# A change to a kernel

A Trainium2 kernel in raw Bass. Each change is traced through the code before it is run; then its result is given, and at the end why.

## The inputs

From the reference program:

~~~python
D_MODEL = 2048
BATCH = 1
SEQ = 256
DEPTH = 1
MEM_LEN = 256
EPS = 1e-6
DN_HEADS = 8
DN_DK = 128
DN_DV = 128
DN_CONV = 4
DN_CHUNK = 64
SWA_HEADS = 8
SWA_KV_HEADS = 2
SWA_DH = 64
WINDOW = 128
SB_HEADS = 4
SB_DH = 128
SB_BLOCK = 128
X_HEADS = 4
X_DH = 128
D_FF = 4096
FFN_CONV = 3
N_BRANCH = 3
DN_QK_WIDTH = DN_HEADS * DN_DK
DN_WIDTH = DN_HEADS * DN_DV
SWA_WIDTH = SWA_HEADS * SWA_DH
SWA_KV_WIDTH = SWA_KV_HEADS * SWA_DH
SB_WIDTH = SB_HEADS * SB_DH
X_WIDTH = X_HEADS * X_DH
IN_SIZES = (2 * DN_QK_WIDTH + DN_WIDTH, DN_WIDTH, DN_HEADS, DN_HEADS, SWA_WIDTH, 2 * SWA_KV_WIDTH, 3 * SB_WIDTH, N_BRANCH * D_MODEL)
IN_COLS = sum(IN_SIZES)
N_MIXERS = 3
N_HEADS = 16
HEAD_DIM = D_MODEL // N_HEADS
D_FF_2 = 4 * D_MODEL
CONV_WIDTH = 31
MOBA_BLOCK = 256
MOBA_TOPK = 3
MOBA_Q_CHUNK = 16
FOX_Q_BLOCK = 128
NORM_EPS = 1e-6
NEG_INF = -1e30
LAYER_MIXERS = tuple(i % N_MIXERS for i in range(DEPTH))
N_CONV = LAYER_MIXERS.count(0)
N_MOBA = LAYER_MIXERS.count(1)
def setup_inputs(seed=0):
    out = dict(first_inputs(seed))
    for name, value in second_inputs(seed + 1).items():
        if name != "x":
            out[name + "_2"] = value
    return out
def setup_inputs(seed=0):
    import zlib
    import numpy as np
    out = dict(_drawn_inputs(seed))
    spreads = {}
    factors = {'norm_mix': 3.388,
     'dn_norm': 8.0,
     'swa_sinks': 29.897,
     'norm_xattn': 8.0,
     'norm_mem': 8.0,
     'norm_ffn': 3.843,
     'norm1_g_2': 4.765,
     'norm2_g_2': 3.184,
     'conv_b_in_2': 4.668,
     'conv_ln_g_2': 4.112,
     'conv_ln_b_2': 4.734,
     'conv_b_out_2': 3.021,
     'conv_dw_b_2': 7.448}
    for name, (base, spread) in spreads.items():
        noise = np.random.default_rng([zlib.crc32(name.encode()), seed]).standard_normal(out[name].shape)
        drawn = base * np.exp(spread * noise) if base else spread * noise
        out[name] = jnp.asarray(drawn.astype(out[name].dtype))
    for name, factor in factors.items():
        out[name] = (out[name] * factor).astype(out[name].dtype)
    return out
~~~

## The kernel

This version passes the check below. Parts that the changes do not touch are left out, as marked.

~~~python
from contextlib import ExitStack, contextmanager
import concourse.bass as bass
from concourse import mybir
ALU = mybir.AluOpType
ACT = mybir.ActivationFunctionType
F32 = mybir.dt.float32
F32R = mybir.dt.float32r
AX_X = mybir.AxisListType.X
P = 128
T = 256
TT = T // P
D = 2048
KT = D // P
CH = 512
UK = 2
SLOTS = 4
EPS = 1e-6
FAR = 1e30
DN_H, DK = 8, 128
# ... lines 20 to 29 left out
CV_B = KT // CV_C
CV_WHOLE = (0, 4)
# ... lines 32 to 36 left out
GROUP = 4
# ... lines 38 to 44 left out
MOD = 6 * D
MOD_W = 1536
MOD_B = MOD_W // P
MOD_G = MOD // MOD_W
def at(base, *loops):
    for register, step in loops:
        base = register * step + base
    return base
# ... lines 53 to 61 left out
    def spot(self, name, c, *loops):
        u, ch, sizes = self.start[name]
        return Spot(self, u + sum(sizes[:c]), ch + c, sizes[c], loops)
    def is_whole(self, u):
        first, chunks, size, which = self.whole
        return first <= u < first + chunks * size and (u - first) % size in which
    def whole_ahead(self, u):
        first, chunks, size, which = self.whole
# ... lines 70 to 73 left out
        self.plan, self.unit, self.chunk, self.size = plan, unit, chunk, size
        self.loops = loops
        self.pair = chunk % 2
# ... lines 77 to 90 left out
class Own:
    def __init__(self, eng, sem):
        self.eng, self.sem, self.n, self.loops = eng, sem, 0, []
    def step(self, ins):
        ins.then_inc(self.sem, 1)
        self.n += 1
        return self.n
    def wait(self, n=None):
        self.eng.wait_ge(self.sem, at(self.n if n is None else n, *self.loops))
    @contextmanager
    def loop(self, times, steps, first=0):
        with self.eng.Fori(first, times) as i:
            start = self.n
            self.n -= first * steps
            self.loops.append((i, steps))
            yield i
            assert self.n - start == (1 - first) * steps, (self.n - start, steps)
            self.loops.pop()
        self.n = start + (times - first) * steps
# ... lines 110 to 125 left out
def build_program(nc, x, mem, w_in, dn_conv, dn_a_log, dn_dt_bias, dn_norm, norm_mix, swa_sinks, w_br_dn, w_br_swa,
# ... lines 127 to 142 left out
    FFN_U, FFN_C = 96, 12
# ... lines 144 to 154 left out
    spot = plan.spot
# ... lines 156 to 177 left out
    with ExitStack() as ctx:
        def sb(name, shape, dt=F32, scope=ctx):
            return scope.enter_context(nc.sbuf_tensor(name, shape, dt))
        def sem(name):
            return ctx.enter_context(nc.semaphore(name))
# ... lines 183 to 207 left out
        y_hi = sb("y_hi", [P, KT, T], F32R)
        y_lo = sb("y_lo", [P, KT, T], F32R)
        ident = sb("ident", [P, P])
        ones = sb("ones", [P, P])
# ... lines 212 to 215 left out
        twice = sb("twice", [P, 2, P])
        dist = sb("dist", [P, 2 * P])
        par = sb("par", [P, n_par])
# ... lines 219 to 224 stand in the diff
        a_exp = sb("a_exp", [2 * DN_H, 1])
        gb_nat = sb("gb_nat", [P, 64])
        g_sum = sb("g_sum", [2 * DN_H, T])
        beta = sb("beta", [2 * DN_H, T])
# ... lines 229 to 256 left out
        mods = ctx.enter_context(ExitStack())
        mod_raw = sb("mod_raw", [P, 2, MOD_W], scope=mods)
        mod_acc = sb("mod_acc", [P, MOD_W], scope=mods)
# ... lines 260 to 291 left out
        with ExitStack() as s:
            pad2 = sb("pad2", [P, 4, FF_TAPS - 1 + T], scope=s)
            ff_g = sb("ff_g", [P, 4, T], scope=s)
            ff_v = sb("ff_v", [P, 4, T], scope=s)
# ... lines 296 to 314 left out
        sums = ctx.enter_context(nc.psum_tensor("sums", [P, 2, 2, CH], F32))
        small = ctx.enter_context(nc.psum_tensor("small", [P, 4, CH], F32))
# ... lines 317 to 341 left out
        norm_gained = sem("norm_gained")
# ... lines 343 to 399 left out
        merged = sem("merged")
# ... lines 401 to 405 left out
        ff_split = sem("ff_split")
        mod_loaded = [sem(f"mod_loaded{i}") for i in range(2)]
        mod_used = sem("mod_used")
        mod_clear = sem("mod_clear")
        mod_summed = sem("mod_summed")
        mod_kept = sem("mod_kept")
# ... lines 412 to 465 left out
        def load_chunk(sp, s, w, row, column, width=CH):
# ... lines 467 to 479 left out
        def round_units(act, s, first, last, beside=None):
# ... lines 481 to 489 left out
        def rest_units(dve, s, first, last, between=None, times=0, beside=None):
            for k in range(first, last):
                if not s.whole(k):
                    dve.wait_ge(hi_ready, s.rounds(k + 1))
                    dve.tensor_tensor(w_lo[:, s.slot(k), :], raw[:, s.slot(k), :], w_hi[:, s.slot(k), :].bitcast(F32),
                                      ALU.subtract).then_inc(lo_ready, 1)
                n, of = k - first, last - first
                for j in range(n * times // of, (n + 1) * times // of):
                    between(j)
                if beside is not None:
                    beside.unit()
        def ahead(s, last=False):
            return SLOTS, s.size + (0 if last else SLOTS)
        def multiply(pe, s, a_hi, a_lo, turned, width=CH, k0=0, before=None, beside=None, to=None):
            if s.chunk >= 2:
                pe.wait_ge(bank_read[s.pair], s.reads())
            n = UK * CH // width
            for k in range(s.size):
                if before is not None:
                    before(k * n, (k + 1) * n)
                whole = s.whole(k)
                if whole:
                    pe.wait_ge(raw_loaded[s.slot(k)], s.loads(k))
                    halves_loaded(pe, s, k)
                else:
                    pe.wait_ge(lo_ready, s.rounds(k + 1))
                hi = (raw if whole else w_hi)[:, s.slot(k), :].rearrange("p (t n) -> p t n", n=width)
                lo = w_lo[:, s.slot(k), :].rearrange("p (t n) -> p t n", n=width)
                for t in range(n):
                    kt = k * n + t
                    end = kt == s.size * n - 1
                    for b in range(width // P) if turned else range(TT):
                        if turned:
                            o = sums[:, s.pair, b // 2, (b % 2) * T:(b % 2 + 1) * T]
                            wh, wl = hi[:, t, b * P:(b + 1) * P], lo[:, t, b * P:(b + 1) * P]
                            ah, al = a_hi[:, k0 + kt, :], a_lo[:, k0 + kt, :]
                            first = kt == 0 and b % 2 == 0
                            steps = [(wh, x_whole[:, kt, 0, :])] if whole else [(wh, ah), (wh, al), (wl, ah)]
                        else:
                            o = sums[:, s.pair, b, 0:width] if to is None else to[:, b, 0:width]
                            ah, al = a_hi[:, k0 + kt, b * P:(b + 1) * P], a_lo[:, k0 + kt, b * P:(b + 1) * P]
                            first = kt == 0
                            steps = [(ah, hi[:, t, :]), (ah, lo[:, t, :]), (al, hi[:, t, :])]
                        for i, (l, r) in enumerate(steps):
                            mm = pe.matmul(o, l, r, start=first and i == 0, stop=end and i + 1 == len(steps), skip_group_check=True)
                mm.then_inc(unit_used, 1)
                if beside is not None:
                    beside.unit()
        def four(bank):
            if bank == 0:
                return sums[:, :, :, :].rearrange("p a b n -> p (a b) n")
            return small[:, :, :]
        def down_sums(i, m):
            return four(i)[:, 2 * m:2 * m + 2, :]
        def multiply_two(pe, s, bank, before=None):
            pe.wait_ge(bank_read[s.pair], s.reads())
            to = four(bank)
            for k in range(s.size):
                if before is not None:
                    before(k * UK, (k + 1) * UK)
                pe.wait_ge(lo_ready, s.rounds(k + 1))
                for t in range(UK):
                    kt = k * UK + t
                    both = x_two[:, kt, :, :].rearrange("p a t -> p (a t)")
                    for b in range(CH // P):
                        c = slice(t * CH + b * P, t * CH + (b + 1) * P)
                        pe.matmul(to[:, b, :], w_hi[:, s.slot(k), c], both, start=kt == 0, stop=False,
                                  skip_group_check=True)
                        mm = pe.matmul(to[:, b, 0:T], w_lo[:, s.slot(k), c], x_two[:, kt, 0, :], start=False,
                                       stop=kt == KT - 1, skip_group_check=True)
                mm.then_inc(unit_used, 1)
# ... lines 561 to 575 left out
        NG = KT // 2
# ... lines 577 to 612 left out
        def split_channels(dve, own, n, v, a_hi, a_lo, first=0, last=NG):
# ... lines 614 to 629 left out
            def before(tile, end):
                turn_rows(pe, n, tmp, min(tile // 2 + 4, NG), min(end // 2 + 4, NG))
                pe.wait_ge(norm_split, NG * n + end // 2)
# ... lines 633 to 635 left out
        NF_FFN, NF_CONV, NF_MLP = range(3)
# ... lines 637 to 698 left out
        def nf_hi_act(act, u, shift, s, k):
            for g in range(NG):
# ... lines 701 to 705 left out
                else:
                    for kt in (2 * g, 2 * g + 1):
                        to = x_whole[:, kt, 0, :] if u == NF_CONV and g in CV_WHOLE else x_hi[:, kt, :]
                        ins = act.activation(to, nf_x[:, kt, :], ACT.Identity, bias=shift(kt))
                ins.then_inc(nf_hi, 1)
        def nf_split_dve(dve, u, shift, s, k):
            def scaled(g):
                dve.wait_ge(nf_gained, 8 * u + g + 1)
                v = nf_x[:, 2 * g:2 * g + 2, :]
                dve.tensor_tensor(v, v, small[:, 0:1, 0:T].to_broadcast([P, 2, T]), ALU.mult).then_inc(nf_scaled, 1)
            dve.wait_ge(nf_wide, u + 1)
            scaled(0)
            for g in range(NG):
# ... lines 719 to 722 left out
                dve.wait_ge(nf_hi, NG * u + g + 1)
# ... lines 724 to 733 left out
        def normed_ready(pe, u, g):
            if u == NF_CONV and g in CV_WHOLE:
                pe.wait_ge(nf_hi, NG * u + g + 1)
# ... lines 737 to 742 left out
        def mem_norm_pe(pe):
            yield 10
            pe.wait_ge(mod_kept, 4)
# ... lines 746 to 759 left out
        def mem_norm_dve(dve, own):
# ... lines 761 to 765 left out
            yield 3
            for g in range(NG):
                split_channels(dve, own, 1, mem_v, x_hi, x_lo, g, g + 1)
# ... lines 769 to 776 stand in the diff
                turn_rows(pe, 2, norm_x2, g, g + 2)
                yield 1
        def cross_norm_act(act):
            added(act, spot("mix_out", 0, (1, 16, 2)), spot("mix_out", 1, (1, 16, 2)))
# ... lines 781 to 784 left out
            for g in range(0, NG, 2):
                norm_act(act, 2, norm_v2, lambda kt: parm("xattn", kt), None, g, g + 2)
                yield 1
        def cross_norm_dve(dve, own):
            rms_mean_dve(dve, 2)
            yield 1
# ... lines 791 to 797 stand in the diff
                split_channels(dve, own, 2, norm_v2, y_hi, y_lo, g, g + 2)
                yield 1
        def cross_soft_pe(pe):
# ... lines 801 to 823 left out
        def soft_max_dve(dve, own, n, s_t, keys, sink):
            st = stat_w[:, n, :, :]
            own.step(dve.tensor_reduce(st[:, 0, :], s_t[:, :, 0:keys], AX_X, ALU.max))
            own.wait()
            if sink is not None:
                own.step(dve.tensor_tensor(st[:, 0, :], st[:, 0, :], sink[:, :], ALU.max))
                own.wait()
                dve.tensor_tensor(st[:, 1, :], sink[:, :], st[:, 0, :], ALU.subtract)
            dve.tensor_scalar(st[:, 2, :], st[:, 0, :], -1.0, None, ALU.mult).then_inc(soft_max, 1)
        def soft_exp_act(act, n, s_t, keys, sink, src=None):
# ... lines 834 to 841 left out
        def soft_prob_dve(dve, own, n, s_t, keys, sink):
            st = stat_w[:, n, :, :]
            dve.wait_ge(soft_exp, n + 1)
            if sink is not None:
                own.step(dve.tensor_tensor(st[:, 3, :], st[:, 3, :], st[:, 1, :], ALU.add))
                own.wait()
            own.step(dve.reciprocal(st[:, 3, :], st[:, 3, :]))
            own.wait()
            dve.tensor_tensor(s_t[:, :, 0:keys], s_t[:, :, 0:keys],
                              st[:, 3, :].unsqueeze(2).to_broadcast([P, 8, keys]), ALU.mult).then_inc(soft_prob, 1)
# ... lines 852 to 904 left out
        def attention_pe(pe):
# ... lines 906 to 933 left out
            for b in range(ST_H):
                pe.matmul(small[:, b, 0:T], st_k[:, b, 0:P], st_q[:, b, :], start=True, stop=True, skip_group_check=True)
                ins = pe.matmul(small[:, b, T:T + P], st_k[:, b, P:T], st_q[:, b, P:T], start=True, stop=True,
                                skip_group_check=True)
# ... lines 938 to 940 left out
            for b in range(ST_H):
                pe.matmul(small[:, b, 0:3 * P], later[:, :], st_e[:, b, :], start=True, stop=False, skip_group_check=True)
                ins = pe.matmul(small[:, b, P:T], ones[:, :], st_e[:, b, T:T + P], start=False, stop=True,
                                skip_group_check=True)
# ... lines 945 to 947 left out
            for b in range(ST_H):
                o = small[:, b // 2, (b % 2) * T:(b % 2 + 1) * T]
                pe.matmul(o, st_v[:, 0, b * P:(b + 1) * P], st_z[:, b, 0:T], start=True, stop=False, skip_group_check=True)
                ins = pe.matmul(o[:, P:T], st_v[:, 1, b * P:(b + 1) * P], st_z[:, b, T:T + P], start=False, stop=True,
                                skip_group_check=True)
# ... lines 953 to 959 left out
        def attention_act(act, own):
# ... lines 961 to 977 left out
            own.wait()
# ... lines 979 to 994 left out
        def attention_dve(dve, own):
# ... lines 996 to 1014 left out
            own.wait()
# ... lines 1016 to 1019 left out
            dve.scalar_tensor_tensor(out=st_e[:, :, :], in0=st_z[:, :, :], scalar=0.0, in1=st_e[:, :, :],
                                     op0=ALU.max, op1=ALU.add).then_inc(st_cost, 1)
            yield 3
            dve.wait_ge(st_summed, 1)
            dve.tensor_tensor(st_z[:, :, :], st_z[:, :, :], small[:, :, 0:3 * P], ALU.subtract).then_inc(st_arg, 1)
            yield 4
            heads_split(dve, own, 3, heads_o[:, :, :], 12)
        def heads_split(dve, own, n, o, first, count=4):
# ... lines 1028 to 1030 left out
            own.wait()
            dve.tensor_tensor(y_lo[:, y, :], o, y_hi[:, y, :].bitcast(F32), ALU.subtract).then_inc(y_split, 1)
        def mod_unit(dve, m, kt, *loops):
            dve.wait_ge(mod_loaded[m % 2], at(16 * (m // 2 + 1), *[(r, 8 * n) for r, n in loops]))
            dve.wait_ge(mod_clear, at(m // 16 + 1, *[(r, n // 16) for r, n in loops]))
            if m > 0:
                dve.wait_ge(mod_used, at(m, *loops))
            c = cond[:, kt:kt + 1] if isinstance(kt, int) else cond[:, bass.ds(kt, 1)]
            dve.scalar_tensor_tensor(out=mod_acc[:, :], in0=mod_raw[:, m % 2, :], scalar=c, in1=mod_acc[:, :],
# ... lines 1040 to 1057 stand in the diff
        def multiply_kv(pe, s, beside):
            pe.wait_ge(bank_read[s.pair], s.reads())
            width = 2 * P
            n = UK * CH // width
            for u in range(s.size):
# ... lines 1063 to 1065 left out
                for t in range(n):
                    kt = u * n + t
                    end = kt == s.size * n - 1
                    wh, wl = hi[:, t, 0:P], lo[:, t, 0:P]
                    for i, (l, r) in enumerate(((wh, x_hi[:, kt, :]), (wh, x_lo[:, kt, :]), (wl, x_hi[:, kt, :]))):
                        pe.matmul(sums[:, s.pair, 0, 0:T], l, r, start=kt == 0 and i == 0, stop=end and i == 2,
                                  skip_group_check=True)
# ... lines 1073 to 1084 left out
        def gates_pe(pe):
            yield 4
            pe.wait_ge(nf_scaled, NG * (NF_CONV + 1))
# ... lines 1088 to 1131 left out
        def two_banks(b):
            return small[:, b:b + 2, :].rearrange("p a n -> p (a n)")
        def by_head(t):
            return t.rearrange("p (b t) -> p b t", b=GROUP)
# ... lines 1136 to 1225 left out
        def delta_dve(dve, own, g):
# ... lines 1227 to 1334 left out
            own.wait()
            own.step(dve.tensor_tensor(w_x, w_x, z_t[:, :, :].rearrange("p b t -> p (b t)"), ALU.mult))
            own.wait()
            y = slice(GROUP * g, GROUP * (g + 1))
            own.step(dve.tensor_copy(y_hi[:, y, :], by_head(w_x)))
            own.wait()
            dve.tensor_tensor(y_lo[:, y, :], by_head(w_x), y_hi[:, y, :].bitcast(F32), ALU.subtract).then_inc(y_split, 1)
        def delta_pe(pe, g):
# ... lines 1343 to 1347 left out
            def halves(bank, lhs, rhs):
                for m in range(MATS):
                    c = slice(HALF * m, HALF * (m + 1))
                    both = [pe.matmul(small[rows_of(d), bank + d, c], lhs[rows_of(d), c], rhs[rows_of(d), c], start=m == 0,
                                      stop=True, skip_group_check=True) for d in range(2)]
# ... lines 1353 to 1355 left out
                pe.wait_ge(ab_kept, 1)
            for i in range(4):
                ins = pe.matmul(small[:, i, :], ones[:, :], w_sq[:, i * CH:(i + 1) * CH], start=True, stop=True)
# ... lines 1359 to 1369 stand in the diff
                for b in range(GROUP):
                    k = qkv[:, GROUP + b, c * P:(c + 1) * P]
                    ins = pe.matmul(small[:, bank, b * P:(b + 1) * P], k, qkv[:, other + b, c * P:(c + 1) * P],
                                    start=b == 0, stop=True, skip_group_check=True)
# ... lines 1374 to 1415 left out
            for m in range(MATS):
                c = slice(HALF * m, HALF * (m + 1))
                ins = pe.matmul(small[HALF:, 1, c], corner(lows, 0, 1)[:, m, :], x_c[0:HALF, c], start=m == 0, stop=True,
                                skip_group_check=True)
# ... lines 1420 to 1423 left out
            for m in range(MATS):
                c = slice(HALF * m, HALF * (m + 1))
                ins = pe.matmul(small[0:HALF, 2, c], prod_c[HALF:, c], corner(w_xt, 1, 1)[:, m, :], start=m == 0, stop=True,
                                skip_group_check=True)
# ... lines 1428 to 1467 left out
        def taps_pe(pe):
            pe.wait_ge(glu_done, CV_B * CV_C)
            pe.wait_ge(cv_added, CV_B * (LAST - 1))
            for b in range(CV_B):
                for t in range(PE_TAPS_LAST):
# ... lines 1473 to 1475 left out
                    pe.matmul(small[:, 2 + LAST % 2, b * T:(b + 1) * T], tap_diag[:, m % RING, :], pad30[:, LAST % 2, b, j:j + T],
                              start=b == 0 and t == 0, stop=t == PE_TAPS_LAST - 1,
                              skip_group_check=True).then_inc(cv_diag_used, 1)
# ... lines 1479 to 1529 left out
        def taps_join(dve, c):
# ... lines 1531 to 1533 left out
            dve.tensor_tensor(o, dve_sums(c).rearrange("p (b t) -> p b t", t=T), o, ALU.add).then_inc(cv_added, CV_B)
        def taps_join_last(dve, own):
# ... lines 1536 to 1539 left out
            own.wait()
            dve.wait_ge(cv_diag_used, CV_B * PE_TAPS_LAST)
            pe_sums = small[:, 2 + LAST % 2, :].rearrange("p (b t) -> p b t", t=T)
            dve.tensor_tensor(o, pe_sums, o, ALU.add).then_inc(cv_added, CV_B)
# ... lines 1544 to 1558 left out
        def sums_pe(pe, c):
            shifted_ready(pe, c)
            for b in range(CV_B):
                ins = pe.matmul(small[:, 0, 0:T], ones[:, :], cv[:, CV_B * c + b, :], start=c == 0 and b == 0,
                                stop=c == CV_C - 1 and b == CV_B - 1, skip_group_check=True)
            ins.then_inc(ln_summed, 1)
            pe.wait_ge(ln_square, c + 1)
            for b in range(CV_B):
                ins = pe.matmul(small[:, 1, 0:T], ones[:, :], cv_sq[:, b, :], start=c == 0 and b == 0,
                                stop=c == CV_C - 1 and b == CV_B - 1, skip_group_check=True)
            ins.then_inc(ln_squared, 1)
        IDENT_MADE = 3
# ... lines 1571 to 1576 stand in the diff
        def _(sp):
            for j, group in enumerate(groups):
                r = 0
                for _, a in group:
                    sp.dma_start(rows_in[r:r + a.shape[0], j, :], a).then_inc(par_loaded, 16)
                    r += a.shape[0]
            sp.dma_start(sinks[:, :], swa_sinks.to_broadcast([P, WIN_H])).then_inc(vec_loaded, 16)
            sp.wait_ge(const_made, 1)
            sp.dma_start(dt_b[0:DN_H, :], dn_dt_bias.rearrange("a n -> n a")).then_inc(vec_loaded, 16)
            sp.dma_start(a_log[0:DN_H, :], dn_a_log.rearrange("a n -> n a")).then_inc(vec_loaded, 16)
# ... lines 1587 to 1633 left out
        def _(pool):
# ... lines 1635 to 1669 left out
            def load_mod(q, kt, slot):
                row = kt * P if isinstance(kt, int) else bass.ds(kt * P, P)
                src = mod_w_2[0][row if not isinstance(row, int) else slice(row, row + P), bass.ds(q * MOD_W, MOD_W)]
                pool.dma_start(mod_raw[:, slot, :], src).then_inc(mod_loaded[slot], 16)
            for j in range(2):
                pool.dma_start(mod_raw[:, j, :], mod_w_2[0][j * P:(j + 1) * P, 0:MOD_W]).then_inc(mod_loaded[j], 16)
            with pool.Fori(1, KT // 2) as v:
                for j in range(2):
                    pool.wait_ge(mod_used, v * 2 + (j - 1))
                    load_mod(0, v * 2 + j, j)
            with pool.Fori(1, MOD_G) as q:
                with pool.Fori(0, KT // 2) as v:
                    for j in range(2):
                        pool.wait_ge(mod_used, at(j - 1, (q, KT), (v, 2)))
                        load_mod(q, v * 2 + j, j)
            pool.wait_ge(y_split, 6)
            pool.dma_start(final_b[:, :], norm_final.rearrange("(a n) -> a n", a=1).to_broadcast([P, D])).then_inc(wide_loaded, 16)
            pool.wait_ge(ff_split, 8)
            pool.wait_ge(mod_kept, MOD_G)
            pool.dma_start(bias_b[:, :], conv_b_out_2.to_broadcast([P, D])).then_inc(bias_loaded, 16)
            for c in range(CV_C):
                pooled(pool, c)
        @block.scalar
        def _(act):
            own = Own(act, act_own)
            def finished(s, more=0):
                act.wait_ge(unit_used, s.units(s.size))
# ... lines 1697 to 1762 left out
            def merge(i, beside):
# ... lines 1764 to 1946 left out
        def _(dve):
# ... lines 1948 to 1950 left out
            def add_sums(s, column, src=None):
                finished(s)
                src = sums[:, s.pair, :, :] if src is None else src
# ... lines 1954 to 1996 left out
            def split_merged(c, n):
                dve.wait_ge(merge_hi, n)
                dve.tensor_tensor(m_lo[:, c, :], turned_merged, m_hi[:, c, :].bitcast(F32), ALU.subtract).then_inc(merged, 1)
            def merge(i, beside):
# ... lines 2001 to 2007 left out
                for m, units in enumerate((5, 5, 4, 2, 0, 0)):
# ... lines 2009 to 2011 left out
                    end = s.size + SLOTS - (1 if m >= 3 else 0)
# ... lines 2013 to 2020 left out
                    dve.tensor_tensor(gates[:, m - 3, :, :], sums[:, s.pair, :, :], gates[:, m - 3, :, :],
                                      ALU.mult).then_inc(bank_read[s.pair], 1)
                    dve.wait_ge(bank_read[s.pair], s.reads(1))
                    if m == 4:
                        own.step(dve.tensor_tensor(gates[:, 0, :, :], gates[:, 0, :, :], gates[:, 1, :, :], ALU.add))
                        own.wait()
# ... lines 2027 to 2036 stand in the diff
            beside = Beside(mem_norm_dve(dve, own))
            kt = 0
            for c, units in enumerate((5, 5, 4, 2)):
                s = spot("mix_out", c % 2, (c // 2, 16, 2))
                def between(j):
                    mod_unit(dve, 4 * KT + kt + j, kt + j)
                    if c == 0 and j == 1:
                        split_merged(slice(12, 16), 4)
                rest_units(dve, s, *ahead(s), between, units, beside)
                add_sums(s, c * CH)
                kt += units
            beside.rest()
            s = spot("mem_k", 0)
            beside = Beside(cross_norm_dve(dve, own))
# ... lines 2051 to 2060 stand in the diff
            for m in range(4):
                s = spot("cross_out", m)
# ... lines 2063 to 2073 stand in the diff
                dve.wait_ge(ff_cross, at(m + 1, (f, 8), (i, 2)))
                dve.tensor_tensor(pad2[:, :, FF_TAPS - 1:], main_half(m), pad2[:, :, FF_TAPS - 1:],
                                  ALU.add).then_inc(bank_read[s.pair], 1)
                dve.wait_ge(bank_read[s.pair], s.reads(1))
                dve.wait_ge(ff_newest, at(m + 1, (f, 8), (i, 2)))
                base = TAPS_DN + FF_STEPS * m
                for j in range(FF_TAPS - 1):
                    for b in range(4):
                        o, u = to[:, b, :], pad2[:, b, j:j + T]
                        w = parm_at("ffn_conv", at(2 * FF // P * j + FF // P * m + b, (f, KT), (i, 4)))
                        if j > 0:
# ... lines 2085 to 2102 stand in the diff
                    dve.wait_ge(tap_done, at(TAPS_DN + 2 * FF_STEPS, (f, 8 * FF_STEPS), (i, 2 * FF_STEPS)))
# ... lines 2104 to 2116 stand in the diff
                    own.wait()
# ... lines 2118 to 2124 stand in the diff
                    if f == 1:
                        dve.wait_ge(wide_loaded, 16)
                        for t in range(TT):
                            dve.wait_ge(nf_squared, NF_SQUARES[NF_CONV] + 2 * TT * c + t + 1)
# ... lines 2129 to 2135 left out
            own.wait()
# ... lines 2137 to 2146 left out
            def shifted(c):
# ... lines 2148 to 2150 left out
                dve.tensor_tensor(o, o, ln_m[:, 0:1, :].to_broadcast([P, CV_B, T]), ALU.add).then_inc(ln_shifted, 1)
# ... lines 2152 to 2168 left out
            own.wait()
            dve.wait_ge(ln_squared, CV_C)
            dve.scalar_tensor_tensor(out=ln_m[:, 2, :], in0=small[:, 1, 0:T], scalar=1.0 / D, in1=ln_m[:, 2, :],
                                     op0=ALU.mult, op1=ALU.subtract).then_inc(ln_var, 1)
            def centred(j):
                o = cv[:, CV_B * j:CV_B * (j + 1), :]
                dve.tensor_tensor(o, o, ln_m[:, 1:2, :].to_broadcast([P, CV_B, T]), ALU.subtract).then_inc(ln_centred, 1)
            def normed(j):
                o = cv[:, CV_B * j:CV_B * (j + 1), :]
                dve.wait_ge(ln_centred, j + 1)
                dve.tensor_tensor(o, o, ln_m[:, 3:4, :].to_broadcast([P, CV_B, T]), ALU.mult).then_inc(ln_normed, 1)
# ... lines 2180 to 2182 left out
            own.wait()
# ... lines 2184 to 2198 left out
            for j in range(4):
# ... lines 2200 to 2209 left out
                dve.tensor_tensor(h[:, :, c], h[:, :, c], tmp, ALU.add).then_inc(h_added, 1)
# ... lines 2211 to 2213 left out
            def up(L):
                with own.loop(2, 4) as i:
                    for m in range(2):
                        s = spot("mlp_up", m, L, (i, 16, 2))
                        rest_units(dve, s, *ahead(s))
                        dve.wait_ge(ml_cross, at(m + 1, (L[0], 4), (i, 2)))
                        dve.tensor_tensor(ml_r[:, :, :], main_half(m), ml_r[:, :, :], ALU.add).then_inc(bank_read[s.pair], 1)
# ... lines 2221 to 2223 left out
                        own.wait()
                        y = bass.ds(i * 8 + 4 * m, 4)
                        own.step(dve.tensor_copy(y_hi[:, y, :], ml_r[:, :, :]))
                        own.wait()
                        dve.tensor_tensor(y_lo[:, y, :], ml_r[:, :, :], y_hi[:, y, :].bitcast(F32),
                                          ALU.subtract).then_inc(ml_split, 1)
            def down(L, i, last):
                for m in range(2):
# ... lines 2232 to 2238 left out
                    dve.tensor_tensor(h[:, :, c], h[:, :, c], ml_t[:, :, :], ALU.add).then_inc(h_added, 1)
# ... lines 2240 to 2249 left out
        def _(pe):
            pe.wait_ge(const_made, IDENT_MADE)
            pe.wait_ge(par_loaded, 16 * n_par_loads)
            for j, group in enumerate(groups):
# ... lines 2254 to 2256 left out
                pe.transpose(small[:, j % 4, 0:n], rows_in[0:n, j, :], ident[0:n, 0:n]).then_inc(par_turned, 1)
# ... lines 2258 to 2261 left out
            for g in range(2):
                for m in range(4):
# ... lines 2264 to 2266 left out
                    multiply(pe, spot("delta", 4 * g + m), x_hi, x_lo, True, beside=beside)
            multiply(pe, spot("window", 0), x_hi, x_lo, True, beside=beside)
            multiply_kv(pe, spot("window", 1), beside)
            for n in range(2):
                multiply(pe, spot("stick", n), x_hi, x_lo, True, beside=beside)
# ... lines 2272 to 2277 stand in the diff
                                           gates[:, 0, t, b * P:(b + 1) * P], ident[:, :])
                ins.then_inc(merge_turned, 1)
            def merge_before(i, wait=False):
                def before(tile, end):
                    if tile == 4:
                        turn_merged(i)
# ... lines 2284 to 2289 stand in the diff
                    multiply(pe, spot("merge", m, L), x_hi, x_lo, False,
                             before=merge_before(i - 1) if i and m == 0 else None, beside=beside)
                if beside is not None:
                    beside.rest()
# ... lines 2294 to 2301 stand in the diff
            beside = Beside(mem_norm_pe(pe))
            for c in range(4):
                multiply(pe, spot("mix_out", c % 2, (c // 2, 16, 2)), m_hi, m_lo, False,
                         before=None if c else merge_before(3, True), beside=beside)
            beside.rest()
            beside = Beside(cross_norm_pe(pe))
            multiply(pe, spot("mem_k", 0), x_hi, x_lo, True,
                     before=lambda tile, end: pe.wait_ge(norm_split, NG + end // 2), beside=beside)
            beside.rest()
            multiply(pe, spot("cross_q", 0), y_hi, y_lo, True,
                     before=lambda tile, end: pe.wait_ge(norm_split, 2 * NG + end // 2))
# ... lines 2313 to 2318 left out
            for b in range(X_H):
                for q in range(TT):
                    o = small[:, b // 2, (b % 2) * T + q * P:(b % 2) * T + (q + 1) * P]
                    for k in range(TT):
                        ins = pe.matmul(o, cr_v[:, k, b * P:(b + 1) * P], cr_pt[:, (b * TT + q) * TT + k, :],
                                        start=k == 0, stop=k == 1, skip_group_check=True)
                if b % 2:
                    ins.then_inc(heads_out, 1)
            for m in range(4):
                multiply(pe, spot("cross_out", m), y_hi, y_lo, False,
                         before=lambda tile, end: pe.wait_ge(y_split, 4 + min(end // 2, 2)))
# ... lines 2330 to 2369 stand in the diff
            nf_turn_pe(pe, NF_CONV, 3)
            nf_wide_pe(pe, NF_CONV)
            beside = Beside(gates_pe(pe))
            multiply(pe, spot("conv_in", 0), x_hi, x_lo, True,
                     before=lambda tile, end: normed_ready(pe, NF_CONV, tile // 2), beside=beside)
            for c in range(1, CV_C):
                multiply(pe, spot("conv_in", c), x_hi, x_lo, True,
                         before=(lambda tile, end: shift_pe(pe) if tile == KT // 2 else None) if c == 2 else None)
# ... lines 2378 to 2383 left out
            def out_before(c):
                def before(tile, end):
                    if c == 0:
                        pe.wait_ge(cv_split, tile // 2 + 1)
                    elif tile == 8:
                        pe.wait_ge(h_added, c)
                        nf_turn_pe(pe, NF_MLP, c - 1)
# ... lines 2391 to 2399 left out
            def down(L, q):
                for i in range(2):
                    for m in range(2):
                        multiply(pe, spot("mlp_down", m, L, (i, 16, 2)), y_hi, y_lo, False, to=down_sums(i, m),
                                 before=(lambda tile, end: pe.wait_ge(ml_split, at(tile // 4 + 1, (q, 4))))
# ... lines 2405 to 2435 left out
~~~

## The check

Each version is built for the chip and then run in the instruction-level simulator with its race detector on. The run must end, and the outputs must be finite and agree with the reference within bounds. A version can fail by a data race, a semaphore race, a deadlock, NaN or inf, wrong values, a read of memory that it has not written, or a refusal by the build. The simulator fills memory that was never written with NaN and refuses most reads of bytes that still belong to an earlier tile.

## Change 1, to the kernel above

~~~diff
--- before.py
+++ after.py
@@ -219,6 +219,7 @@
         cond = sb("cond", [P, KT])
         mod = sb("mod", [P, 6 * KT])
         eff = sb("eff", [P, 2, KT])
+        mod_col = sb("mod_col", [P, MOD_B])
         sinks = sb("sinks", [P, WIN_H])
         dt_b = sb("dt_b", [2 * DN_H, 1])
         a_log = sb("a_log", [2 * DN_H, 1])
@@ -769,8 +770,9 @@
                 yield 2
         def cross_norm_pe(pe):
             yield 1
+            pe.wait_ge(norm_gained, 2 * NG)
             mod_sum(pe, 5 * KT)
-            yield 2
+            yield 3
             pe.wait_ge(mod_kept, 5)
             pe.wait_ge(norm_scaled, 3 * TT)
             for g in range(0, NG, 2):
@@ -791,7 +793,7 @@
             rms_rstd_dve(dve, own, 2)
             scale_rows(dve, h, norm_x2)
             yield 1
-            mod_keep(dve, 4, 5)
+            mod_keep(dve, own, 4, 5)
             clear_mod(dve)
             yield 1
             for g in range(0, NG, 2):
@@ -1040,18 +1042,19 @@
                                      op0=ALU.mult, op1=ALU.add).then_inc(mod_used, 1)
         def clear_mod(dve):
             dve.memset(mod_acc[:, :], 0.0).then_inc(mod_clear, 1)
-        mod_spare = sums[:, spot("cross_out", 2).pair, 0, 0:MOD_B]
-        mod_ffn = sums[:, 1, 0, 0:MOD_B]
-        def mod_sum(pe, used, to=small[:, 3, 0:MOD_B]):
+        def mod_sum(pe, used, to=small[:, 1:4, :]):
             pe.wait_ge(mod_used, used)
             for b in range(MOD_B):
-                ins = pe.matmul(to[:, b:b + 1], mod_acc[:, b * P:(b + 1) * P], ones[:, 0:1], start=True, stop=True)
+                ins = pe.transpose(to[:, b // 4, (b % 4) * P:(b % 4 + 1) * P], mod_acc[:, b * P:(b + 1) * P], ident[:, :])
             ins.then_inc(mod_summed, 1)
-        def mod_keep(dve, q, summed, src=small[:, 3, 0:MOD_B]):
+        mod_ffn = four(0)[:, 0:3, :]
+        def mod_keep(dve, own, q, summed, src=small[:, 1:4, :]):
             dve.wait_ge(mod_summed, summed)
+            own.step(dve.tensor_reduce(mod_col[:, :], src.rearrange("p a (b n) -> p (a b) n", n=P), AX_X, ALU.add))
+            own.wait()
             to = mod[:, q * MOD_B:(q + 1) * MOD_B] if isinstance(q, int) else mod[:, bass.ds(q * MOD_B, MOD_B)]
             b = parm("mod_b", q * MOD_B, MOD_B) if isinstance(q, int) else parm_at("mod_b", q * MOD_B, MOD_B)
-            dve.tensor_tensor(to, src, b, ALU.add).then_inc(mod_kept, 1)
+            dve.tensor_tensor(to, mod_col[:, :], b, ALU.add).then_inc(mod_kept, 1)
         def added(eng, *chunks):
             for s in chunks:
                 eng.wait_ge(bank_read[s.pair], s.reads(1))
@@ -1359,11 +1362,12 @@
             ins.then_inc(dn_sumsq, 1)
             yield 4
             pe.wait_ge(dn_rnorm, 2 * g + 1)
-            for first, src, row in ((0, g_sum, GROUP * g), (2, beta, DN_H + GROUP * g)):
+            for first, column in ((0, GROUP * g), (2, 32 + DN_H + GROUP * g)):
                 for b in range(GROUP):
-                    ins = pe.matmul(by_head(two_banks(first))[:, b, :],
-                                    ident[0:2 * DN_H, row + b:row + b + 1].to_broadcast([2 * DN_H, P]), src[:, :],
-                                    start=b % 2 == 0, stop=True, skip_group_check=True)
+                    for c in range(TT):
+                        k = column + 16 * c + b
+                        ins = pe.transpose(by_head(two_banks(first))[:, b, c * P:(c + 1) * P],
+                                           gb_nat[:, k:k + 1].to_broadcast([P, P]), ident[:, :])
             ins.then_inc(dn_rows_b, 1)
             yield 1
             def products(bank, c, other):
@@ -1571,6 +1575,9 @@
         TAPS_DN = 6 * 4 * DN_TAPS
         FF_STEPS = 4 * (FF_TAPS - 1)
         LATE = 2
+        MOD_CROSS = 6
+        MOD_UP = (((3, 2), (3, 2), (0, 3), (3, 2)), ((2, 1), (2, 1), (2, 1), (2, 1)))
+        MOD_DOWN = ((2, 3, 3, 0), (0, 2, 2, 0))
         MERGE_L = (32, 6)
         w_in0, up0, down0, w1, w2 = w_in[0], w_up[0], w_down[0], mlp_w1_2[0], mlp_w2_2[0]
         @block.sync
@@ -2027,10 +2034,10 @@
                     elif m == 5:
                         dve.tensor_tensor(gates[:, 0, :, :], gates[:, 0, :, :], gates[:, 2, :, :],
                                           ALU.add).then_inc(merge_sum, 1)
+                        mod_keep(dve, own, i, at(1, (i, 1)))
                     rest_units(dve, s, end, end + 1)
-                mod_keep(dve, i, at(1, (i, 1)))
             merge(0, beside)
-            with own.loop(4, 1, 1) as i:
+            with own.loop(4, 2, 1) as i:
                 merge(i, None)
             dve.wait_ge(x_loaded, 32)
             clear_mod(dve)
@@ -2051,10 +2058,10 @@
             rest_units(dve, s, *ahead(s), beside=beside)
             beside.rest()
             s = spot("cross_q", 0)
-            rest_units(dve, s, *ahead(s), lambda j: mod_unit(dve, 5 * KT + j, j), 8)
+            rest_units(dve, s, *ahead(s), lambda j: mod_unit(dve, 5 * KT + j, j), MOD_CROSS)
             s = spot("mem_v", 0)
             beside = Beside(cross_soft_dve(dve, own))
-            rest_units(dve, s, *ahead(s), lambda j: mod_unit(dve, 5 * KT + 8 + j, 8 + j), 2, beside)
+            rest_units(dve, s, *ahead(s), beside=beside)
             beside.rest()
             for a in range(2):
                 heads_split(dve, own, 4 + a, cr_o[:, 2 * a:2 * a + 2, :], 2 * a, 2)
@@ -2063,11 +2070,9 @@
                 rest_units(dve, s, SLOTS, SLOTS + 1)
                 add_sums(s, m * CH)
                 if m < 3:
-                    rest_units(dve, s, SLOTS + 1, s.size + SLOTS,
-                               lambda j: mod_unit(dve, 5 * KT + 10 + 2 * m + j, 10 + 2 * m + j), 2)
+                    rest_units(dve, s, SLOTS + 1, s.size + SLOTS)
             nf_var_dve(dve, own, NF_FFN)
             nf_diag_dve(dve, own, NF_FFN)
-            mod_keep(dve, 5, 6, mod_spare)
             nf_split_dve(dve, NF_FFN, None, s, SLOTS + 1)
             own.step(dve.memset(pad2[:, :, 0:FF_TAPS - 1], 0.0))
             def up_taps(s, to, f, i, m):
@@ -2085,18 +2090,25 @@
                             dve.wait_ge(tap_done, at(base + 4 * (j - 1) + b + 1, (f, 8 * FF_STEPS), (i, 2 * FF_STEPS)))
                         dve.scalar_tensor_tensor(out=o, in0=u, scalar=w, in1=o, op0=ALU.mult,
                                                  op1=ALU.add).then_inc(tap_done, 1)
+            def mods():
+                for m in range(5 * KT + MOD_CROSS, 8 * KT):
+                    mod_unit(dve, m, m % KT)
+                    yield m
+            ffn_mods = mods()
+            def next_mod(j):
+                next(ffn_mods)
             for f in range(2):
                 L = (f, FFN_U, FFN_C)
-                clear_mod(dve)
                 rest_units(dve, spot("ffn_up", 0, L), SLOTS, SLOTS + LATE)
-                with own.loop(4, 2) as i:
+                for i in range(4):
                     s = spot("ffn_up", 0, L, (i, 16, 2))
-                    rest_units(dve, s, SLOTS + LATE, s.size + SLOTS,
-                               lambda j: mod_unit(dve, 6 * KT + j, i * 4 + j, (f, KT), (i, 4)), 2)
+                    rest_units(dve, s, SLOTS + LATE, s.size + SLOTS, next_mod, MOD_UP[f][i][0])
+                    if (f, i) == (0, 2):
+                        mod_keep(dve, own, 5, 6)
+                        clear_mod(dve)
                     up_taps(s, ff_g, f, i, 0)
                     s = spot("ffn_up", 1, L, (i, 16, 2))
-                    rest_units(dve, s, SLOTS, s.size,
-                               lambda j: mod_unit(dve, 6 * KT + 2 + j, i * 4 + (2 + j), (f, KT), (i, 4)), 2)
+                    rest_units(dve, s, SLOTS, s.size, next_mod, MOD_UP[f][i][1])
                     rest_units(dve, s, s.size, s.size + SLOTS)
                     up_taps(s, ff_v, f, i, 1)
                     rest_units(dve, s, s.size + SLOTS, s.size + SLOTS + LATE)
@@ -2104,13 +2116,13 @@
                     dve.wait_ge(silu_done, at(1, (f, 4), (i, 1)))
                     own.step(dve.tensor_tensor(ff_v[:, :, :], ff_v[:, :, :], ff_g[:, :, :], ALU.mult))
                     own.wait()
-                    own.step(dve.tensor_copy(y_hi[:, bass.ds(i * 4, 4), :], ff_v[:, :, :]))
+                    y = slice(i * 4, i * 4 + 4)
+                    own.step(dve.tensor_copy(y_hi[:, y, :], ff_v[:, :, :]))
                     own.wait()
-                    dve.tensor_tensor(y_lo[:, bass.ds(i * 4, 4), :], ff_v[:, :, :],
-                                      y_hi[:, bass.ds(i * 4, 4), :].bitcast(F32), ALU.subtract).then_inc(ff_split, 1)
-                mod_keep(dve, 6 + f, 7 + f, mod_ffn)
+                    dve.tensor_tensor(y_lo[:, y, :], ff_v[:, :, :], y_hi[:, y, :].bitcast(F32),
+                                      ALU.subtract).then_inc(ff_split, 1)
                 if f == 1:
-                    dve.wait_ge(mod_kept, MOD_G)
+                    dve.wait_ge(mod_kept, 7)
                     for k, name in enumerate(("n1", "n2")):
                         own.step(dve.scalar_tensor_tensor(out=eff[:, k, :], in0=mod[:, (1 + 3 * k) * KT:(2 + 3 * k) * KT], scalar=1.0,
                                                           in1=parm(name, 0, KT), op0=ALU.add, op1=ALU.mult))
@@ -2118,7 +2130,11 @@
                 for c in range(4):
                     s = spot("ffn_down", c % 2, L, (c // 2, 16, 2))
                     end = s.size + SLOTS - 1
-                    rest_units(dve, s, SLOTS + (0 if c else LATE), end)
+                    rest_units(dve, s, SLOTS + (0 if c else LATE), end, next_mod, MOD_DOWN[f][c])
+                    if c == 3:
+                        mod_keep(dve, own, 6 + f, 7 + f, mod_ffn)
+                        if f == 0:
+                            clear_mod(dve)
                     add_sums(s, c * CH, down_sums(c // 2, c % 2))
                     if f == 0 or c < 3:
                         rest_units(dve, s, end, end + 1)
@@ -2272,6 +2288,7 @@
             multiply(pe, spot("stick", 2), x_hi, x_lo, False, beside=beside)
             def turn_merged(i):
                 pe.wait_ge(merge_sum, i + 1)
+                pe.wait_ge(mod_kept, i + 1)
                 for b in range(4):
                     for t in range(TT):
                         ins = pe.transpose(small[:, b // 2, (b % 2) * T + t * P:(b % 2) * T + (t + 1) * P],
@@ -2284,6 +2301,13 @@
                     if wait:
                         pe.wait_ge(merged, tile // 4 + 1)
                 return before
+            def sum_before(i):
+                def before(tile, end):
+                    if tile == 2:
+                        if i:
+                            pe.wait_ge(merged, i)
+                        mod_sum(pe, at(KT, (i, KT)))
+                return before
             def merge(i, beside):
                 L = (i, *MERGE_L)
                 for m in range(3):
@@ -2294,8 +2318,7 @@
                 for m, k0 in ((3, 0), (4, 8), (5, 12)):
                     if i == 0:
                         pe.wait_ge(y_split, m - 1)
-                    multiply(pe, spot("merge", m, L), y_hi, y_lo, False, k0=k0)
-                mod_sum(pe, at(KT, (i, KT)))
+                    multiply(pe, spot("merge", m, L), y_hi, y_lo, False, k0=k0, before=sum_before(i) if m == 5 else None)
             merge(0, beside)
             for i in range(1, 4):
                 merge(i, None)
@@ -2330,40 +2353,43 @@
                 if m:
                     added(pe, spot("cross_out", m - 1))
                     nf_turn_pe(pe, NF_FFN, m - 1)
-            mod_sum(pe, 6 * KT, mod_spare)
             added(pe, spot("cross_out", 3))
             nf_turn_pe(pe, NF_FFN, 3)
             nf_wide_pe(pe, NF_FFN)
             def half(f, first):
                 L = (f, FFN_U, FFN_C)
-                with pe.Fori(first, 4) as i:
+                for i in range(first, 4):
                     for m in range(2):
-                        multiply_two(pe, spot("ffn_up", m, L, (i, 16, 2)), m)
-                added(pe, spot("ffn_up", 0, L, (3, 16, 2)))
-                mod_sum(pe, at(7 * KT, (f, KT)), mod_ffn)
+                        s = spot("ffn_up", m, L, (i, 16, 2))
+                        if (f, i, m) == (0, 2, 1):
+                            pe.wait_ge(mod_kept, 6)
+                        multiply_two(pe, s, m, sum_up if (f, i, m) == (0, 2, 0) else None)
+            def sum_up(tile, end):
+                if tile == 8:
+                    added(pe, spot("ffn_up", 1, (0, FFN_U, FFN_C), (1, 16, 2)))
+                    mod_sum(pe, 6 * KT)
             def down_before(f, c):
                 def before(tile, end):
                     if c == 0:
                         pe.wait_ge(ff_split, 4 * f + tile // 4 + 1)
                     elif f and tile == 4:
                         pe.wait_ge(nf_final, TT * c)
-                        if c == 1:
-                            pe.wait_ge(mod_kept, MOD_G)
                         nf_turn_pe(pe, NF_CONV, c - 1)
+                    elif c == 3 and tile == 10:
+                        added(pe, spot("ffn_down", 0, (f, FFN_U, FFN_C)), spot("ffn_down", 1, (f, FFN_U, FFN_C)))
+                        mod_sum(pe, (7 + f) * KT, mod_ffn)
                 return before
             def down_ffn(f):
                 for c in range(4):
                     s = spot("ffn_down", c % 2, (f, FFN_U, FFN_C), (c // 2, 16, 2))
-                    if c == 1:
-                        pe.wait_ge(mod_kept, 7 + f)
                     if f == 1 and c == 3:
                         pe.wait_ge(nf_gained, 8 * NF_CONV + 4)
                     multiply(pe, s, y_hi, y_lo, False, before=down_before(f, c), to=down_sums(c // 2, c % 2))
-            pe.wait_ge(mod_kept, 6)
             multiply_two(pe, spot("ffn_up", 0), 0, lambda tile, end: normed_ready(pe, NF_FFN, tile // 2))
             multiply_two(pe, spot("ffn_up", 1), 1)
             half(0, 1)
             down_ffn(0)
+            pe.wait_ge(mod_kept, 7)
             half(1, 0)
             down_ffn(1)
             pe.wait_ge(nf_final, TT * 4)
~~~

### Trace

1. Hunks in diff order.
- A new `mod_col` [P, 12] in SBUF.
- `cross_norm_pe`: a wait on `norm_gained` before `mod_sum`, and one more yield. `cross_norm_dve`: passes `own`.
- `mod_sum`/`mod_keep`: twelve transposes into three PSUM banks, then a reduce into `mod_col`. `mod_spare` is gone and `mod_ffn` becomes `four(0)[:, 0:3, :]`.
- `delta_pe`: row broadcasts come from `gb_nat` transposes.
- New tables `MOD_CROSS`, `MOD_UP`, `MOD_DOWN`.
- DVE merge: `mod_keep` moves into m == 5, and the loop has 2 own steps.
- DVE cross and FFN: modulation units are redistributed through `ffn_mods`, and the FFN loop is unrolled over i.
- PE: `turn_merged` waits `mod_kept`; `sum_before`, `sum_up` and `down_before` place the sums. Waits on `mod_kept` move.
- The Pool block has no hunk.

2. Does the new sum mean the same thing? The transpose of `mod_acc[:, b*P:(b+1)*P]` puts column c on partition c and the 128 partial sums along the free axis. The reduce over `"p a (b n) -> p (a b) n"` on [P, 3, 512] gives [P, 12], because 512 = 4 × 128 lets a and b merge. `mod_col[:, :]` is [P, 12] and is written in full before `own.wait()` and the add. Transposes write fp32 to PSUM, at most 512 columns per bank, and the only PSUM input of the reduce is `src`. Values and operands hold.

3. Unit counts. The cross phase does units 80..85 (`MOD_CROSS` = 6). `mods()` yields 86..127, which is 42. `MOD_UP[0]` sums to 5+5+3+5 = 18 and `MOD_DOWN[0]` to 8, so 26 = 10 + 16. `MOD_UP[1]` gives 12 and `MOD_DOWN[1]` 4, so 16. Total 42, which agrees.
Before the keep at (0, 2) the units done are 3+2+3+2 = 10, i.e. 86..95, so group 5 is complete and `mod_sum(pe, 6 * KT)` can see 96. The entry for (0, 2) first chunk is 0, so nothing touches `mod_acc` between the sum and `clear_mod`. Unit 96 waits `mod_clear` ≥ 7, which that clear supplies. After c == 3 of f = 0 the eighth clear serves unit 112.

4. Merge. In chunk 5 at tile 2 the PE waits `merged` ≥ i for i > 0, then `mod_used` ≥ 16(i+1). DVE units 5+5+4+2 were done in chunks 0..3, before it needs chunk 5 finished, so the PE proceeds. The DVE keep follows in chunk 5. `turn_merged(i)` writes `small` banks 0 and 1 only after `mod_kept` ≥ i+1, so the sum in banks 1..3 has been read. The own steps per trip are the add at m == 4 and the reduce, 2, matching `own.loop(4, 2, 1)`.

5. FFN banks. `multiply_two` with bank 0 writes `sums`, with bank 1 writes `small`. `sum_up` writes `small[:, 1:4]` during (0, 2, 0) after `added` on chunk 1 of i = 1; chunk 1 of i = 2 waits `mod_kept` ≥ 6. In the down phase c = 0, 1 use `four(0)` and c = 2, 3 use `four(1)`. At c = 3 the sum into `four(0)` follows `added` on both earlier chunks. `half(1, 0)` waits `mod_kept` ≥ 7 before reusing `sums`. Those orders close.

6. Delta rows. `gb_nat` is [P, 64]; the largest column is 32 + 8 + 4 + 16 + 3 = 63, so it is in bounds. The transpose of a broadcast column gives the column's 128 tokens in every row. The lines that fill `gb_nat` are left out, so whether column 0..31 holds the same values as `g_sum` cannot be read here.

7. `mod_raw` loads on Pool, whose lines are unchanged. For q = 7 the wait is `at(j - 1, (q, KT), (v, 2))`:
- unit 124 (v = 6, j = 0) waits `mod_used` ≥ 123;
- unit 125 waits ≥ 124;
- unit 126 (v = 7, j = 0) waits ≥ 125;
- unit 127 waits ≥ 126.
Each equals the use of the previous occupant of the slot, so no buffer is overwritten early. What stands behind them on Pool, though? After the loops come `pool.wait_ge(y_split, 6)` and the DMA of `final_b` with `.then_inc(wide_loaded, 16)`. Pool runs its stream in order, so that DMA is issued only once `mod_used` has reached 126.

8. Who waits on `wide_loaded`? In the DVE down loop, inside `for c in range(4)` (the next lines use `2 * TT * c`): `if f == 1: dve.wait_ge(wide_loaded, 16)`. Its first meeting is f = 1, c = 0.
What is `mod_used` there? After f = 0 the units through 111 are done. `MOD_UP[1]` adds 12, units 112..123, so `mod_used` = 124. `MOD_DOWN[1]` is `(0, 2, 2, 0)`: c = 0 adds none. Before the change all 16 units of f = 1 ran inside the up loop, so `mod_used` was 128 here and Pool had passed its loops.

9. Follow it. At f = 1, c = 0:
- DVE does its `rest_units` and `add_sums`, then waits `wide_loaded` ≥ 16.
- Pool has issued loads of units 124 and 125 and stands at the load of 126, waiting `mod_used` ≥ 125.
- The increment to 125 comes from unit 124, which the DVE executes in c = 1 through `next_mod`, behind the wait at c = 0.
So DVE waits on Pool and Pool on DVE. Could another increment satisfy the wait? The only printed increment of `wide_loaded` is the `final_b` load, and a threshold of 16 is one DMA's full count. If an earlier DMA raised it, 16 would not show that `final_b` landed. Some Pool and sync lines are left out, but no printed line provides a second source.

10. Could the DVE skip past? The waits and `scalar_tensor_tensor` units sit on one queue in order, so unit 124 cannot overtake the wait. The PE cannot help, as only `mod_unit` increments `mod_used`. `pool.wait_ge(mod_kept, MOD_G)` comes later on Pool still.

11. Weighing. The sum's arithmetic, unit totals, clears and bank reuse hold on the printed lines; the `gb_nat` contents stay unseen. The cycle of steps 7 to 9 is met on every schedule, in the second half's first down chunk: two units per chunk were moved behind a DVE wait whose DMA sits on Pool behind the loads those units release. The forecast is a hang there, before any output is finished.

Verdict before the run: it deadlocks (chance of passing: 6 in 100).

### Result

The version deadlocked.

~~~text
DeadlockException: Deadlock detected!
simulate(): machine quiescent with 40 timeline(s) still parked — deadlock:
  core 0 I-18754: parked on SemWait { wait: SyncWait { sync_type: semaphore, id: 204, ant_name: Some("nf_final"), wait_mode: sem_ge_imm, wait_value: Some(2), wait_reg: None }, receive_overhead_ns: 29 }
  core 0 I-18772
~~~

## Trying a fix

Step 9 found it: the PE parked on `nf_final` ≥ 2 is `TT * c` at c = 1, starved by the DVE's `wide_loaded` wait. The other parked waits are cut. Pool must issue `final_b` before group 7's loads, which keeps the new spread of units.

~~~diff
--- before.py
+++ after.py
@@ -1685,11 +1685,14 @@
                     pool.wait_ge(mod_used, v * 2 + (j - 1))
                     load_mod(0, v * 2 + j, j)
-            with pool.Fori(1, MOD_G) as q:
+            def load_group(q):
                 with pool.Fori(0, KT // 2) as v:
                     for j in range(2):
                         pool.wait_ge(mod_used, at(j - 1, (q, KT), (v, 2)))
                         load_mod(q, v * 2 + j, j)
+            with pool.Fori(1, MOD_G - 1) as q:
+                load_group(q)
             pool.wait_ge(y_split, 6)
             pool.dma_start(final_b[:, :], norm_final.rearrange("(a n) -> a n", a=1).to_broadcast([P, D])).then_inc(wide_loaded, 16)
+            load_group(MOD_G - 1)
             pool.wait_ge(ff_split, 8)
             pool.wait_ge(mod_kept, MOD_G)
~~~

The last load of group 6 needs `mod_used` ≥ 110, reached in the first half's down chunks, so `final_b` no longer depends on units behind its own wait. Unit order and slot thresholds stay. The DMA now starts earlier, still after `y_split` ≥ 6; bytes it shares with a left-out tile could race. A hidden clash between the c = 3 sum and the norm's turns in PSUM, or an unseen `gb_nat` column, could also appear. Chance of passing: 75 in 100.

The patched version passed the check.

The run confirms that moving the `final_b` load cures the cycle, and neither the feared byte race nor a clash in PSUM showed; the patched version was not run on a chip. No wait was dropped or loosened, and all unit tables stay. Group 7's loads now queue behind `y_split` ≥ 6 and the issue of `final_b`. The try's "must" is stricter than needed: by the counts of step 9, any place among group 7's loads ahead of the wait for unit 126's load would break the cycle too. The 110 is met in the first half's third down chunk.

## Why change 1 failed

The deciding rule comes from the code: each queue's waits hold back everything behind them, so a load that the DVE needs must not stand on Pool behind loads that only later DVE work releases.

Before the change, all 16 units of the second half ran in the up loop, ahead of the `wide_loaded` wait. A chip would hang too (not run): the Trainium skill's page "Debugging Trainium Hangs" lists unsatisfiable semaphore waits as a cause.

The trace in hindsight. The forecast was right, and steps 7 to 9 decided it. Recounting gives the same: 10 + 16 + 16 = 42 units from 86 on, 12 of the last 16 before the down phase. Step 6 left the contents of `gb_nat` open, and step 9 the unseen Pool and sync lines; the deadlock, and a repair that only moves the `final_b` load, fit there being no other source for `wide_loaded`. The patched version keeps the `gb_nat` transposes, so that doubt is settled for the check. The trace named no second fault, and none showed.

To carry over. When work that releases buffered loads is moved later, list what else the loading queue issues after those loads, and check that the working engine waits for none of it, directly or through another engine, before doing the work that releases the loads in front of it.
